# A change to a kernel

A Trainium2 kernel in raw Bass. Each change is traced through the code before it is run; then its result is given, and at the end why.

## The inputs

From the reference program:

~~~python
D_MODEL = 1024
BATCH = 1
SEQ = 256
DEPTH = 2
GRID_W = 64
RMS_EPS = 1e-6
LB_FLOOR = 1e-12
MASK_VALUE = -1e30
A_DK = 128
A_DV = A_DK
A_WIDTH = D_MODEL // 2
A_HEADS = A_WIDTH // A_DK
HGRN_CHUNK = 32
B_DH = 64
B_WIDTH = D_MODEL - A_WIDTH
B_HEADS = B_WIDTH // B_DH
NA_KR = 8
NA_KC = 16
C_CONFIGS = ((128, 1), (512, 4), (2048, 16))
C_GROUPS = len(C_CONFIGS)
C_DH = 64
C_WIDTH = D_MODEL // 2
C_HPG = C_WIDTH // C_DH
ATTN_BLOCK = 128
POOL_WINDOWS = (2, 4, 8, 16)
POOL_CH = D_MODEL - C_WIDTH
POOL_GC = POOL_CH // len(POOL_WINDOWS)
D_FF = ((8 * D_MODEL // 3 + 255) // 256) * 256
FFN_CONV = 3
EVEN_IN = 5 * A_WIDTH + 3 * B_WIDTH
ODD_IN = 3 * C_GROUPS * C_WIDTH + POOL_CH
MIX_W = D_MODEL
N_EVEN = (DEPTH + 1) // 2
N_ODD = DEPTH // 2
kernel_name = 'hybrid_hgrn2_natten_dilated_pool_encoder'
F32 = jnp.float32
_drawn_inputs = setup_inputs
def setup_inputs(seed: int = 0) -> dict:
    key = jax.random.key(seed)
    ks = jax.random.split(key, 20)
    nrm = lambda k, shape, s=1.0: s * jax.random.normal(k, shape, F32)
    return {
        'x': nrm(ks[0], (BATCH, SEQ, D_MODEL)),
        'c': nrm(ks[1], (BATCH, D_MODEL)),
        'ada_w': nrm(ks[2], (DEPTH, D_MODEL, 6 * D_MODEL), 0.5 * D_MODEL ** -0.5),
        'ada_b': nrm(ks[3], (DEPTH, 6 * D_MODEL), 0.02),
        'norm_mix_g': 1.0 + nrm(ks[4], (DEPTH, D_MODEL), 0.1),
        'norm_ffn_g': 1.0 + nrm(ks[5], (DEPTH, D_MODEL), 0.1),
        'even_w_in': nrm(ks[6], (N_EVEN, D_MODEL, EVEN_IN), D_MODEL ** -0.5),
        'even_w_out': nrm(ks[7], (N_EVEN, MIX_W, D_MODEL), MIX_W ** -0.5),
        'hgrn_lb_logits': nrm(ks[8], (N_EVEN, A_WIDTH)),
        'hgrn_norm_g': 1.0 + nrm(ks[9], (N_EVEN, A_DV), 0.1),
        'na_rpb': nrm(ks[10], (N_EVEN, B_HEADS, 2 * NA_KR - 1, 2 * NA_KC - 1), 0.1),
        'odd_w_in': nrm(ks[11], (N_ODD, D_MODEL, ODD_IN), D_MODEL ** -0.5),
        'odd_w_out': nrm(ks[12], (N_ODD, MIX_W, D_MODEL), MIX_W ** -0.5),
        'pool_w': nrm(ks[13], (N_ODD, len(POOL_WINDOWS), POOL_GC, POOL_GC), POOL_GC ** -0.5),
        'pool_scale': 1.0 + nrm(ks[14], (N_ODD, POOL_CH), 0.1),
        'ffn_w_up': nrm(ks[15], (DEPTH, D_MODEL, 2 * D_FF), D_MODEL ** -0.5),
        'ffn_conv_w': nrm(ks[16], (DEPTH, FFN_CONV, D_FF), FFN_CONV ** -0.5),
        'ffn_conv_b': nrm(ks[17], (DEPTH, D_FF), 0.02),
        'ffn_w_down': nrm(ks[18], (DEPTH, D_FF, D_MODEL), D_FF ** -0.5),
        'final_norm_g': 1.0 + nrm(ks[19], (D_MODEL,), 0.1),
    }
def setup_inputs(seed=0):
    import zlib
    import numpy as np
    out = dict(_drawn_inputs(seed))
    spreads = {}
    factors = {'hgrn_norm_g': 3.635, 'na_rpb': 8.0, 'pool_scale': 3.041, 'ffn_conv_b': 8.0}
    for name, (base, spread) in spreads.items():
        noise = np.random.default_rng([zlib.crc32(name.encode()), seed]).standard_normal(out[name].shape)
        drawn = base * np.exp(spread * noise) if base else spread * noise
        out[name] = __import__('jax').numpy.asarray(drawn.astype(out[name].dtype))
    for name, factor in factors.items():
        out[name] = (out[name] * factor).astype(out[name].dtype)
    return out
~~~

## The kernel

This version passes the check below. Parts that the changes do not touch are left out, as marked.

~~~python
from contextlib import ExitStack
from functools import partial
import numpy as np
import concourse.bass as bass
from concourse import mybir
ALU = mybir.AluOpType
ACT = mybir.ActivationFunctionType
AX_X = mybir.AxisListType.X
F32 = mybir.dt.float32
F32R = mybir.dt.float32r
I32 = mybir.dt.int32
P = 128
D = 1024
T = 256
KT = D // P
TT = T // P
# ... lines 17 to 20 left out
FT = D_FF // P
GRID_W, NA_KR, NA_KC = 64, 8, 16
NA_HEADS, DH = 8, 64
# ... lines 24 to 27 left out
SCALE = DH ** -0.5
UNIT = 2048
RAW = 4
SPLIT = 2
EI, EO, UP0, DN0, OI, OO, UP1, DN1, UNITS = (0, 16, 20, 42, 53, 73, 77, 99, 110)
N_EI, N_EO, N_UP, N_DN, N_OI, N_OO = 16, 4, FT, FT // 2, 20, 4
ADA1, ADA2, ADA3, ADA4, ADAS = 8, 32, 56, 80, 88
ADA1_POOL = 20
ODD = (0, 2, 4, 6, 8, 10, 12, 14, 16, 18, 19, 1, 3, 5, 7, 9, 11, 13, 15, 17)
FIRST_HEADS, POOL_UNITS, LAST_SCORES = 9, 11, 17
BESIDE = {9: (0,), 10: (1,), 11: (2,), 12: (3,), 13: (4,), 14: (5,), 15: (6,), 16: (7,), 18: (8,), 19: (9, 10)}
BESIDE_ENDS = 11
LATE_TILES = (1, 2, 1, 2, 1, 2, 1, 2, 1, 1, 1, 1, 1, 1, 1, 1, 1, 1, 1, 1)
LAST_TILES = tuple(range(4, 20, 2))
LEVELS = (1, 2, 4, 8, 16, 32, 64, 128)
GLA_STEPS = 1 + len(LEVELS)
GLA_DONE = 2 * GLA_STEPS - 1
# ... lines 45 to 50 stand in the diff
C_PICK = C_EPS + 1
C_HMEAN = C_PICK + 63
C_NAT = C_HMEAN + P
C_LVL = C_NAT + GRID_W
C_FLIP = C_LVL + (SMALL - 1) * SB
C_DIST = C_FLIP + P
C_INV = C_DIST + TT * ROW
C_ALL = C_INV + 4 * T
V_C, V_ADAB = 0, 8
V_NMIX, V_NFFN, V_FIN, V_PSC, V_LB, V_HG, V_CB = 104, 120, 136, 144, 148, 152, 153
V_CW = 197
V_ALL = V_CW + 2 * 3 * FT
NORM_AT = (0, 11, 19, 30)
ADDED = 5
# ... lines 65 to 100 left out
def encoder(nc, x, c, ada_w, ada_b, norm_mix_g, norm_ffn_g, even_w_in, even_w_out, hgrn_lb_logits, hgrn_norm_g,
            na_rpb, odd_w_in, odd_w_out, pool_w, pool_scale, ffn_w_up, ffn_conv_w, ffn_conv_b, ffn_w_down,
            final_norm_g, consts_in, out):
    with ExitStack() as ctx:
        place = [(nc.sbuf_base + 63) // 64 * 64]
        def at(name, shape, dt, offset):
            return nc.alloc_sbuf_tensor_at(name, shape, dt, offset=offset)
        def sb(name, shape, dt=F32):
            n = 4
            for s in shape[1:]:
                n *= s
            t = at(name, shape, dt, place[0])
            place[0] += (n + 63) // 64 * 64
            return t
        def sem(name):
            return ctx.enter_context(nc.semaphore(name))
        w_raw = sb("w_raw", [P, RAW, UNIT])
        at_w = place[0]
        w_hi = sb("w_hi", [P, SPLIT, UNIT], F32R)
        w_lo = sb("w_lo", [P, SPLIT, UNIT], F32R)
        ada_raw = sb("ada_raw", [P, 2, 1024])
        mod_acc = sb("mod_acc", [P, 4096])
        xT = sb("xT", [P, KT, T])
        work = sb("work", [P, KT, T])
        consts = sb("consts", [P, C_ALL])
        vecs = sb("vecs", [P, V_ALL])
        cact = sb("cact", [P, KT])
        mods = sb("mods", [P, 2, 48])
# ... lines 129 to 137 stand in the diff
        h_hi = sb("h_hi", [P, KT, T], F32R)
        h_lo = sb("h_lo", [P, KT, T], F32R)
        arena = place[0]
        assert arena + 69 * 1024 <= nc.sbuf_usable_end, (arena, nc.sbuf_usable_end)
        K = 1024
        squared = [at(f"squared{n}", [P, KT, T], F32, arena + first * K) for n, first in enumerate((40, 60, 60, 60, 60))]
        ada_first = [at(f"ada_first{k}", [P, 2048], F32, arena + 8 * k * K)[:] for k in range(5)]
        ada_first += [ada_raw[:].rearrange("p s n -> p (s n)"), mod_acc[:, 2048:4096],
                      work[:].rearrange("p k t -> p (k t)")]
        x_tok = at("x_tok", [P, TT, D], F32, arena + 40 * K)
        rows_a = at("rows_a", [104, P], F32, arena + 48 * K)
        rows_b = at("rows_b", [93, P], F32, arena + 49 * K)
        rows_c = at("rows_c", [3 * FT, 2, P], F32, arena + 50 * K)
        RPB_RUN = 5 * (2 * NA_KC - 1) + GRID_W
        nflip = at("nflip", [P, NA_HEADS, 224], F32, arena + 56 * K)
# ... lines 153 to 160 stand in the diff
        own_k = at("own_k", [P, A_HEADS * T], F32, h_at + 4 * K)[:]
        o_sq = at("o_sq", [P, A_HEADS * T], F32, arena + 44 * K)[:]
        o_rms = at("o_rms", [P, A_HEADS * T], F32, h_at + 8 * K)[:]
        hid_hi = at("hid_hi", [P, FT, T], F32R, arena)
        hid_lo = at("hid_lo", [P, FT, T], F32R, arena + 22 * K)
        conv = at("conv", [P, 2, T], F32, arena + 44 * K)
        gated = at("gated", [P, 2, T], F32, arena + 46 * K)
        hid = at("hid", [P, 2, T], F32, arena + 48 * K)
        zo = at("zo", [P, N_OI, 512], F32, arena)
        wrap_hi = at("wrap_hi", [P, KT, 2 * 64], F32R, arena + 40 * K)
        wrap_lo = at("wrap_lo", [P, KT, 2 * 64], F32R, arena + 44 * K)
        cpt = at("cpt", [P, 2, ROW], F32, arena + 48 * K)
        ctok = at("ctok", [P, 2, P], F32, arena + 51 * K)
        PADW = T + 16
        pu = at("pu", [P, 4, PADW], F32, arena + 52 * K)
        s2 = at("s2", [P, 4, PADW], F32, arena + 52 * K + 4352)
        s4 = at("s4", [P, 3, PADW], F32, arena + 52 * K + 2 * 4352)
        s8 = at("s8", [P, 2, PADW], F32, arena + 52 * K + 2 * 4352 + 3264)
        pmean = at("pmean", [P, 4, T], F32, arena + 52 * K)
# ... lines 180 to 186 left out
        acc = ctx.enter_context(nc.psum_tensor("acc", [P, 2, 512], F32))
        big = ctx.enter_context(nc.psum_tensor("big", [P, 4, 512], F32))
        aux = ctx.enter_context(nc.psum_tensor("aux", [P, 2, 512], F32))
        diag_banks = [aux[:, 0], aux[:, 1], acc[:, 0], acc[:, 1]]
        ident = consts[:, C_ID:C_ID + P]
# ... lines 192 to 217 left out
        z_evicted, x_updated, dve_chain = sem("z_evicted"), sem("x_updated"), sem("dve_chain")
# ... lines 219 to 221 left out
        scored, shifted, exp_done, turned, probs_kept, attended, out_taken, out_turned, out_placed = (
            sem("scored"), sem("shifted"), sem("exp_done"), sem("turned"), sem("probs_kept"), sem("attended"),
            sem("out_taken"), sem("out_turned"), sem("out_placed"))
# ... lines 225 to 233 left out
        y_turned, y_copied = sem("y_turned"), [[sem(f"y_copied{t}{half}") for half in (0, 1)] for t in range(TT)]
# ... lines 235 to 256 left out
        def _(sp):
# ... lines 258 to 273 left out
            def load(i, n, src, halves_of="k"):
# ... lines 275 to 277 left out
                if halves_of == "k":
                    k = src.shape[1]
                    dst = w_raw[:, slot, :].rearrange("p (k n) -> p k n", k=k)
                    for part in (slice(0, k // 2), slice(k // 2, k)):
                        sp.dma_start(dst[:, part, :], src[:, part, :]).then_inc(w_landed[slot], 16)
                else:
                    dst = w_raw[:, slot, :].rearrange("p (k h n) -> p k h n", k=KT, h=2)
                    for h in (0, 1):
                        sp.dma_start(dst[:, :, h, :], src[:, :, h, :]).then_inc(w_landed[slot], 16)
# ... lines 287 to 339 left out
            for half in (0, 1):
                for t in range(TT):
                    cols = slice(half * 512, (half + 1) * 512)
# ... lines 343 to 346 left out
        def _(pool):
# ... lines 348 to 362 left out
            def link(ins):
                done[0] += 1
                ins.then_inc(pool_step, 1)
                pool.wait_ge(pool_step, done[0])
# ... lines 367 to 378 left out
            for h in range(A_HEADS):
                cols = slice(h * T, (h + 1) * T)
# ... lines 381 to 383 left out
            pool.tensor_tensor(qk[:, 2, :], qT, fT[0], ALU.mult).then_inc(gates_ready, 1)
            pool.wait_ge(z_evicted, N_EI)
            pool.tensor_tensor(own_k, qk[:, 0, :], qk[:, 3, :], ALU.add).then_inc(own_ready, 1)
# ... lines 387 to 390 left out
            def add_squares(idx, base):
                for k in range(1, ADDED):
# ... lines 393 to 395 left out
                    pool.tensor_tensor(squared[idx][:, 0, :], squared[idx][:, 0, :], squared[idx][:, k, :],
                                       ALU.add).then_inc(sq_summed, 1)
            add_squares(2, 0)
            pool.wait_ge(z_evicted, N_EI + POOL_UNITS)
# ... lines 400 to 423 left out
        def _(act):
            def split_hi(i, n, parts=(0, 1)):
                if isinstance(i, int) and n >= UNITS:
                    return
                if not isinstance(i, int) or n >= SPLIT:
                    act.wait_ge(w_used, i * 4 + n - SPLIT + 1)
                act.wait_ge(w_landed[n % RAW], (i + n // RAW + 1) * 32)
                for half in parts:
                    part = slice(half * UNIT // 2, (half + 1) * UNIT // 2)
                    nc.scalar.activation(w_hi[:, n % SPLIT, part], w_raw[:, n % RAW, part], ACT.Copy).then_inc(s_hi, 1)
# ... lines 434 to 440 left out
            def rms(idx):
                act.wait_ge(norm_sum, idx + 1)
                nc.scalar.activation(rstd[:], aux[:, 0, 0:T], ACT.Sqrt, bias=consts[:, C_EPS:C_EPS + 1]).then_inc(
                    rms_ready, 1)
            def norm(idx, shift):
                for k in range(KT):
                    act.wait_ge(norm_mul, idx * KT + k + 1)
                    nc.scalar.activation(h_hi[:, k, :], work[:, k, :], ACT.Identity,
                                         bias=shift[:, k:k + 1]).then_inc(h_hi_ready, 1)
# ... lines 450 to 452 left out
            nc.scalar.activation(vecs[:, 0:V_ALL], aux[:, 0, 0:V_ALL], ACT.Copy).then_inc(vecs_ready, 1)
            act.wait_ge(vecs_ready, 1)
            nc.scalar.activation(cact[:], vecs[:, V_C:V_C + KT], ACT.Silu).then_inc(cact_ready, 1)
            for b in range(4):
                act.wait_ge(x_turned, b + 1)
                nc.scalar.activation(xT[:, 2 * b:2 * b + 2, :].rearrange("p k t -> p (k t)"), big[:, b, :],
                                     ACT.Copy).then_inc(x_ready, 1)
# ... lines 460 to 465 left out
            def in_step(first, zbuf, scale):
                def step(i, n):
                    act.wait_ge(w_used, i * 4 + n + 1)
                    to = zbuf[:, bass.ds(i * 4 + (n - first), 1), :].rearrange("p u n -> p (u n)")
                    nc.scalar.activation(to, acc[:, (n - first) % 2, :], ACT.Copy, scale=scale).then_inc(z_evicted, 1)
                    if isinstance(i, int) and n + SPLIT in (EO, EO + 1):
                        return
                    split_hi(i, n + SPLIT)
                return step
            stream(act, EI, 12, 4, in_step(EI, ze, 1.0))
            act.wait_ge(lb_diff, 1)
            nc.scalar.activation(lbt[:, 1, :], lbt[:, 0, :], ACT.Exp).then_inc(lb_exp, 1)
            act.wait_ge(z_evicted, 10)
            for n in range(EI + 12, EI + N_EI):
                in_step(EI, ze, 1.0)(0, n)
                d = n - EI - 12
                if d == 0:
                    act.wait_ge(bias_kept, NA_HEADS)
                if d < 2:
                    nc.scalar.activation(qk[:, 3 * d, :], fT[d], ACT.Sigmoid, scale=-1.0).then_inc(gate_act, 1)
                    act.wait_ge(gate_act, 2 * d + 1)
# ... lines 487 to 516 stand in the diff
            nc.scalar.activation(diag[:], diag_banks[0].rearrange("p (b q) -> p b q", q=SB), ACT.Copy).then_inc(diag_taken, 1)
            act.wait_ge(out_placed, STEPS // 2)
            nc.scalar.activation(h_hi[:, 4:8, :], work[:, 4:8, :], ACT.Copy).then_inc(h_hi_ready, 1)
            act.wait_ge(gla_done, GLA_DONE - 2)
            flat = att[:].rearrange("p h t n -> p h (t n)")
            for row, col in ((0, SB), (0, 7 * SB), (SB, 0), (SB, 6 * SB)):
                nc.scalar.activation(flat[row:row + SB, :, col:col + SB], big[row:row + SB, :, col:col + SB], ACT.Copy)
            act.wait_ge(gla_done, GLA_DONE)
            nc.scalar.activation(flat[:, 0:2, P:T + P], aux[:, 0, :].rearrange("p (h n) -> p h n", h=2), ACT.Copy).then_inc(att_copied, 1)
            for b in (0, 1):
                act.wait_ge(gla_out, b + 1)
                nc.scalar.activation(work[:, 2 * b:2 * b + 2, :].rearrange("p k t -> p (k t)"), big[:, b, :],
                                     ACT.Copy).then_inc(gla_sq, 1)
                nc.scalar.activation(o_sq[:, b * 512:(b + 1) * 512], big[:, b, :], ACT.Square).then_inc(gla_sq, 1)
            for b in (0, 1):
                act.wait_ge(gla_mean, b + 1)
                nc.scalar.activation(o_rms[:, b * 512:(b + 1) * 512], aux[:, b, :], ACT.Sqrt,
                                     bias=consts[:, C_EPS:C_EPS + 1]).then_inc(gla_rms, 1)
            for b in (0, 1):
                act.wait_ge(gla_normed, b + 1)
                nc.scalar.activation(h_hi[:, 2 * b:2 * b + 2, :], work[:, 2 * b:2 * b + 2, :], ACT.Copy).then_inc(h_hi_ready, 1)
# ... lines 538 to 549 left out
            def ffn(l, first_up, first_down, idx):
                norm(idx, mods[:, l, 24:32])
                def up_step(i, n):
# ... lines 553 to 558 left out
                    nc.scalar.activation(conv[:, a, :], acc[:, a, 0:T], ACT.Identity,
                                         bias=vecs[:, bass.ds(i * 4 + (V_CB + l * FT + u), 1)],
# ... lines 561 to 567 left out
                    nc.scalar.activation(hid_hi[:, bass.ds(i * 4 + u, 1), :].rearrange("p u n -> p (u n)"),
                                         hid[:, a, :], ACT.Copy).then_inc(hid_hi_ready, 1)
# ... lines 570 to 579 left out
            def dilated(s):
                base, r = STEPS, s - 2
                if 0 <= r < STEPS:
                    act.wait_ge(turned, base + r + 1)
                    if r >= 2:
                        act.wait_ge(attended, base + r - 1)
                    nc.scalar.activation(cpt[:, r % 2, :], aux[:, r % 2, 0:ROW], ACT.Copy).then_inc(probs_kept, 1)
                if s < STEPS:
                    act.wait_ge(shifted, base + s + 1)
                    nc.scalar.activation(cs[s % 4], cs[s % 4], ACT.Exp, bias=stat[:, s % 4, 1:2],
                                         accum_out=stat[:, s % 4, 2:3]).then_inc(exp_done, 1)
                if s >= 5 and s % 2:
                    j = (s - 5) // 2
                    act.wait_ge(out_turned, base // 2 + j + 1)
                    nc.scalar.activation(by_residue(work[:, j // 2, :])[:, 2 * (j % 2):2 * (j % 2) + 2, :],
                                         big[:, 3, 0:P].rearrange("p (r b) -> p r b", r=2), ACT.Copy).then_inc(out_placed, 1)
            def odd_step(p):
                n, u, bank = OI + p, ODD[p], acc[:, p % 2, :]
                act.wait_ge(w_used, n + 1)
                if u < 14:
                    nc.scalar.activation(zo[:, u, :], bank, ACT.Copy, scale=SCALE if u < 6 else 1.0).then_inc(z_evicted, 1)
                elif u < 18:
                    for side in (0, 1):
                        lane = slice(64 * side, 64 * side + 64)
# ... lines 604 to 607 left out
                    ins.then_inc(z_evicted, 1)
                else:
                    nc.scalar.activation(zo[:, u, :].rearrange("p (g b r) -> p g r b", g=2, r=RES),
                                         bank.rearrange("p (g r b) -> p g r b", g=2, r=RES), ACT.Copy).then_inc(z_evicted, 1)
                if p < N_OI - 1:
                    split_hi(0, n + SPLIT)
            for p in range(N_OI):
# ... lines 615 to 622 left out
                if p == 3:
                    act.wait_ge(h_lo_ready, NORM_AT[2] + KT)
                    for to, frm in ((wrap_hi, h_hi), (wrap_lo, h_lo)):
                        nc.scalar.activation(to[:, :, 0:64], frm[:, :, 3 * 64:4 * 64].bitcast(F32),
                                             ACT.Copy).then_inc(wrapped, 1)
                        nc.scalar.activation(to[:, :, 64:128], frm[:, :, 0:64].bitcast(F32), ACT.Copy).then_inc(wrapped, 1)
            act.wait_ge(pool_taken, 4)
            nc.scalar.activation(h_hi[:, 4:8, :], work[:, 4:8, :], ACT.Copy).then_inc(h_hi_ready, 1)
            for s in range(BESIDE_ENDS, STEPS + 4):
# ... lines 632 to 636 left out
                if s in (12, STEPS + 3):
                    half = 0 if s == 12 else 1
                    act.wait_ge(out_placed, STEPS // 2 + 4 * (half + 1))
                    nc.scalar.activation(h_hi[:, 2 * half:2 * half + 2, :], work[:, 2 * half:2 * half + 2, :],
                                         ACT.Copy).then_inc(h_hi_ready, 1)
# ... lines 642 to 645 left out
            nc.scalar.activation(rstd[:, 0:TT], big[:, 1, 0:TT], ACT.Sqrt, bias=consts[:, C_EPS:C_EPS + 1]).then_inc(rms_ready, 1)
# ... lines 647 to 652 left out
        def _(dve):
            chained = [0]
            def link(ins):
                chained[0] += 1
                ins.then_inc(dve_chain, 1)
                dve.wait_ge(dve_chain, chained[0])
            def split_lo(i, n, parts=(0, 1)):
                if isinstance(i, int) and n >= UNITS:
                    return
                for half in parts:
                    part = slice(half * UNIT // 2, (half + 1) * UNIT // 2)
                    dve.wait_ge(s_hi, i * 8 + 2 * n + half + 1)
                    dve.tensor_tensor(w_lo[:, n % SPLIT, part], w_raw[:, n % RAW, part],
                                      w_hi[:, n % SPLIT, part].bitcast(F32), ALU.subtract).then_inc(s_lo, 1)
            def add_tile(k, q, slot, i2, t2, landed=ada_landed, before=ADA1, apart=0):
# ... lines 668 to 672 left out
                dve.scalar_tensor_tensor(out=sums, in0=ada_raw[:, slot, :], scalar=cact[:, bass.ds(k, 1)], in1=sums,
                                         op0=ALU.mult, op1=ALU.add).then_inc(ada_used, 1)
            def keep_mods(e, count, bank):
                dve.wait_ge(mod_gathered, e + 1)
                dve.tensor_copy(mod_rows[0:count, :], bank[0:count, 0:P]).then_inc(mod_kept, 1)
            def take_mods(e, l, first, count, bank):
                dve.wait_ge(mod_summed, e + 1)
                at = 48 * l + first
                cols = slice(V_ADAB + at, V_ADAB + at + count)
                dve.tensor_tensor(mods[:].rearrange("p l n -> p (l n)")[:, at:at + count], bank[:, P:P + count],
                                  vecs[:, cols], ALU.add).then_inc(mod_ready, 1)
                dve.wait_ge(mod_ready, e + 1)
            def make_gain(idx, l, first, v):
                dve.scalar_tensor_tensor(out=gain[:, idx, :], in0=mods[:, l, first:first + KT], scalar=1.0,
                                         in1=vecs[:, v:v + KT], op0=ALU.add, op1=ALU.mult).then_inc(gain_ready, 1)
            def reciprocal_rms(idx):
                dve.wait_ge(rms_ready, idx + 1)
                dve.reciprocal(rstd[:], rstd[:]).then_inc(rstd_ready, 1)
                dve.wait_ge(rstd_ready, idx + 1)
            LAG = 2
            def norm(idx, shift, order=lambda a: (a, a)):
# ... lines 694 to 696 left out
                for step in range(KT + LAG):
                    if step < KT:
                        dve.scalar_tensor_tensor(out=order(work[:, step, :])[0], in0=order(xT[:, step, :])[1],
                                                 scalar=gain[:, idx, step:step + 1], in1=order(rstd[:])[1], op0=ALU.mult,
                                                 op1=ALU.mult).then_inc(norm_mul, 1)
# ... lines 702 to 714 left out
            for k in range(KT):
                dve.wait_ge(first_landed[k], 16)
                if k == 0:
                    dve.tensor_scalar(sums, ada_first[k], cact[:, 0:1], None, ALU.mult).then_inc(ada_used, 1)
                else:
                    dve.wait_ge(ada_used, k)
                    dve.scalar_tensor_tensor(out=sums, in0=ada_first[k], scalar=cact[:, k:k + 1], in1=sums,
                                             op0=ALU.mult, op1=ALU.add).then_inc(ada_used, 1)
# ... lines 723 to 732 left out
            def add_first(tile):
                pooled = tile < ADA1_POOL
                add_tile(tile % KT, tile // KT, tile % 2, 0, (ADA1 + tile) // 2, ada_landed if pooled else rest_landed,
                         ADA1 if pooled else ADA1 + ADA1_POOL)
# ... lines 737 to 744 left out
            def keep_bias(first, last):
                for b in range(first, last):
                    dve.wait_ge(bias_turned, b + 1)
                    mask = consts[:, C_NAT:C_NAT + GRID_W].unsqueeze(1).to_broadcast([P, 6, GRID_W])
                    dve.tensor_tensor(nbias[:, b], big[:, b % 4, 0:6 * GRID_W].rearrange("p (e c) -> p e c", c=GRID_W), mask,
                                      ALU.add).then_inc(bias_kept, 1)
            stream(dve, EI, 8, 4, in_loop)
            in_step(EI + 8, (8, 9))
            in_step(EI + 9, (10, 11))
            dve.wait_ge(s_const, 16)
            keep_bias(0, 4)
            in_step(EI + 10, (12, 13))
            in_step(EI + 11, (14, 15))
            keep_bias(4, NA_HEADS)
            for n, tiles in ((12, (16, 17)), (13, (18,)), (14, (19,)), (15, ())):
                in_step(EI + n, tiles)
            dve.wait_ge(lb_exp, 1)
            link(dve.reciprocal(lbt[:, 2, :], lbt[:, 1, :]))
            link(dve.tensor_tensor(lbt[:, 3, :], lbt[:, 1, :], lbt[:, 2, :], ALU.mult))
# ... lines 764 to 808 stand in the diff
                dve.wait_ge(diag_taken, s)
                col = C_LVL + (s - 1) * SB
                mask = consts[:, col:col + SB].bitcast(I32).unsqueeze(1).to_broadcast([P, A_HEADS * TT, SB])
                dve.copy_predicated(diag[:], mask, src).then_inc(diag_taken, 1)
            dve.wait_ge(own_ready, 1)
            for n in range(len(LEVELS) - 1):
                if n < len(LEVELS) - 2:
                    pairs = tot[n].rearrange("p (b two) -> p b two", two=2)
                    link(dve.tensor_tensor(tot[n + 1], pairs[:, :, 0], pairs[:, :, 1], ALU.mult))
                for c in (0, 1):
                    dve.wait_ge(gla_done, 2 * (n + 1) + c)
                    grow(dve, 2, 1, n, c)
                    grow(dve, 0, 0, n, c).then_inc(gla_grown, 1)
                if n:
                    take_diag(n)
            dve.wait_ge(diag_taken, SMALL)
            for q in range(P // SB):
                rows = slice(SB * q, SB * (q + 1))
# ... lines 827 to 830 left out
            dve.tensor_copy(att[:, 2:4].rearrange("p h t n -> p h (t n)")[:, :, P:T + P],
                            aux[:, 1, :].rearrange("p (h n) -> p h n", h=2)).then_inc(att_ready, 1)
# ... lines 833 to 836 left out
            def head_pair(b):
# ... lines 838 to 846 left out
                dve.tensor_tensor(o, o, gT[:, part], ALU.mult).then_inc(gla_normed, 1)
# ... lines 848 to 850 left out
            def out_projection(l, first):
                sq = squared[1 + 2 * l]
                for n in range(first, first + N_EO):
                    last = n == first + N_EO - 1
                    if n >= first + 2:
# ... lines 856 to 859 left out
                        dve.tensor_tensor(sq[:, 0:2, :], sq[:, 0:2, :], sq[:, k:k + 2, :], ALU.add).then_inc(sq_added, 1)
                    for g in (0, 1):
                        k, bank = 2 * (n - first) + g, (n - first + (g if last else 0)) % 2
# ... lines 863 to 866 left out
                        dve.scalar_tensor_tensor(out=xT[:, k, :], in0=acc[:, bank, g * T:(g + 1) * T],
                                                 scalar=mods[:, l, 16 + k:17 + k], in1=xT[:, k, :], op0=ALU.mult,
                                                 op1=ALU.add).then_inc(x_updated, 1)
# ... lines 870 to 886 left out
            def ffn(l, first_up, first_down, idx):
# ... lines 888 to 891 left out
                def up_step(adding):
                    def step(i, n):
# ... lines 894 to 898 left out
                        dve.scalar_tensor_tensor(out=conv[:, a, 1:T], in0=acc[:, a, 0:T - 1], scalar=tap(0),
                                                 in1=conv[:, a, 1:T], op0=ALU.mult, op1=ALU.add).then_inc(conv_taps, 1)
                        dve.wait_ge(conv_taps, nu * 2 + 1)
                        dve.scalar_tensor_tensor(out=conv[:, a, 0:T - 1], in0=acc[:, a, 1:T], scalar=tap(2),
                                                 in1=conv[:, a, 0:T - 1], op0=ALU.mult, op1=ALU.add).then_inc(conv_taps, 1)
                        split_lo(i, n + SPLIT, (0,))
                        dve.wait_ge(silu_ready, nu + 1)
                        dve.tensor_tensor(hid[:, a, :], gated[:, a, :], acc[:, a, T:2 * T], ALU.mult).then_inc(hid_ready, 1)
# ... lines 907 to 938 left out
                for k in range(KT):
# ... lines 940 to 944 left out
                    dve.scalar_tensor_tensor(out=xT[:, k, :], in0=summed,
                                             scalar=mods[:, l, 40 + k:41 + k], in1=xT[:, k, :], op0=ALU.mult,
                                             op1=ALU.add).then_inc(x_updated, 1)
# ... lines 948 to 994 left out
            dve.reciprocal(rstd[:, 0:TT], rstd[:, 0:TT]).then_inc(rstd_ready, 1)
            dve.wait_ge(rstd_ready, 5)
            for half, bank in ((0, acc[:, 1, :]), (1, big[:, 0, :])):
                dve.wait_ge(y_turned, half + 1)
                dve.tensor_scalar(y_tok[:, 1, half * 512:(half + 1) * 512], bank, rstd[:, 1:2], None,
                                  ALU.mult).then_inc(y_copied[1][half], 1)
        @block.tensor
        def _(pe):
# ... lines 1003 to 1010 left out
            def feature_major(n, a, h_from=None, order=range(KT), per=1, beside=()):
                steps = [(k, g) for k in order for g in (0, 1)] if h_from is not None else \
                    [(k, g) for g in (0, 1) for k in range(KT)]
                for count, (k, g) in enumerate(steps):
                    if h_from is not None and count % (2 * per) == 0:
                        pe.wait_ge(h_lo_ready, h_from + count // (2 * per) + 1)
                    cols = slice(k * 256 + g * P, k * 256 + (g + 1) * P)
# ... lines 1018 to 1023 left out
            def token_major(n, a, order=None, beside=()):
                for t in range(TT):
                    for k in range(KT):
                        cols = slice(k * 256, (k + 1) * 256)
# ... lines 1028 to 1047 left out
            def norm_sum_of(idx, first=0, last=KT):
                for k in range(first, last):
                    pe.wait_ge(norm_sq, KT * idx + k + 1)
                    ins = pe.matmul(aux[:, 0, 0:T], mean_w, squared[idx][:, k, :], start=(k == 0), stop=(k == KT - 1),
                                    skip_group_check=True)
                if last == KT:
                    ins.then_inc(norm_sum, 1)
            def norm_sum_down(idx, base):
                rest = list(range(ADDED, KT))
                for n, k in enumerate(rest[:-1] + [0] + rest[-1:]):
# ... lines 1058 to 1061 left out
                    ins = pe.matmul(aux[:, 0, 0:T], mean_w, squared[idx][:, k, :], start=(n == 0), stop=(n == len(rest)),
                                    skip_group_check=True)
                ins.then_inc(norm_sum, 1)
            def norm_sum_of_sums(idx, l):
                pe.wait_ge(sq_added, 2 * l + 2)
                for n, k in enumerate((0, 1, KT - 2, KT - 1)):
                    pe.wait_ge(norm_sq, KT * idx + k + 1)
                    ins = pe.matmul(aux[:, 0, 0:T], mean_w, squared[idx][:, k, :], start=(n == 0), stop=(n == 3),
                                    skip_group_check=True)
                ins.then_inc(norm_sum, 1)
            def last_of(n, a):
                for g in (0, 1):
                    if g:
                        pe.wait_ge(x_updated, (KT if n < OO else 3 * KT) - 2)
                    for k in range(KT):
                        cols = slice(k * 256 + g * P, k * 256 + (g + 1) * P)
# ... lines 1078 to 1092 left out
            def mod_turn(e, count, bank):
                pe.wait_ge(mod_kept, e + 1)
                pe.transpose(bank[:, P:P + count], mod_rows[0:count, :], ident[0:count, 0:count]).then_inc(mod_summed, 1)
# ... lines 1096 to 1111 left out
            mod_sum(0, ADA1, 16, aux[:, 1])
            mod_turn(0, 16, aux[:, 1])
            units(EI, EI, 6, feature_major, z_evicted, 0, h_from=NORM_AT[0])
            units(EI, EI + 6, 2, token_major, z_evicted, 0)
            def turn_bias(first, last):
                for b in range(first, last):
                    if b >= 4:
                        pe.wait_ge(bias_kept, b - 3)
                    run = nflip[:, b, :]
                    windows = bass.AP(run.tensor, run.offset, [run.ap[0], [2 * NA_KC - 1, 6], [1, GRID_W]])
                    pe.matmul(big[:, b % 4, 0:6 * GRID_W], consts[:, C_FLIP:C_FLIP + P], windows, start=True,
                              stop=True).then_inc(bias_turned, 1)
            units(EI, EI + 8, 2, feature_major, z_evicted, 0)
            pe.wait_ge(s_const, 16)
            pe.wait_ge(s_bias, 16 * 2)
            turn_bias(0, 4)
            units(EI, EI + 10, 2, feature_major, z_evicted, 0)
# ... lines 1129 to 1177 stand in the diff
            pe.wait_ge(gates_ready, 1)
            for s in range(GLA_STEPS):
                h = LEVELS[s - 1]
                for c in (0, 1):
                    if s >= 2:
# ... lines 1183 to 1190 stand in the diff
                        if s < SMALL:
                            for b in range(T // SB):
                                tok = hd * T + b * SB
                                row, col = (b % 2) * SB, (hd * TT + b // 2) * SB
                                to = diag_banks[s % 4][row:row + SB, col:col + SB]
                                if s == 0:
                                    ins = pe.matmul(to, own_k[:, tok:tok + SB], qT[:, tok:tok + SB], start=True, stop=True,
                                                    skip_group_check=True)
                                    continue
                                for side, k, q in ((1, 0, 2), (0, 3, 1)):
                                    ins = pe.matmul(side_of(to, h, side), qk[:, k, tok:tok + SB],
                                                    side_of(qk[:, q, tok:tok + SB], h, side), start=True, stop=True,
                                                    skip_group_check=True)
                            continue
                        for b in range(T // (2 * h)):
                            for d in (0, 1):
# ... lines 1207 to 1212 left out
                                ins = pe.matmul(to, flat[:, k0:k0 + h], flat[:, q0:q0 + h], start=True, stop=True,
                                                skip_group_check=True)
# ... lines 1215 to 1233 left out
            def head_mean(b):
                pe.wait_ge(gla_sq, 2 * b + 2)
                pe.matmul(aux[:, b, :], hmean_w, o_sq[:, b * 512:(b + 1) * 512], start=True, stop=True).then_inc(
                    gla_mean, 1)
            def part_of(n, u, ks, ready, first=False, last=False):
                split_ready(0, 2, n)
                pe.wait_ge(h_lo_ready, ready)
                for count, k in enumerate(ks):
                    for g in (0, 1):
                        cols = slice(k * 256 + g * P, k * 256 + (g + 1) * P)
# ... lines 1244 to 1259 left out
            def ffn(l, first_up, first_down, idx):
                norm_sum_of_sums(idx, l)
                units(first_up, first_up, N_UP, feature_major, hid_ready, l * FT, h_from=NORM_AT[idx])
                def down_unit(i, n):
# ... lines 1264 to 1269 left out
                    for kk, g in order:
                        hk = bass.ds(i * 4 + (2 * u + kk), 1)
                        hh = [a[:, hk, :].rearrange("p u n -> p (u n)") for a in (hid_hi, hid_lo)]
                        cols = slice(kk * D + g * P, kk * D + (g + 1) * P)
# ... lines 1274 to 1320 left out
            def dilated(s):
                base = STEPS
                if s < STEPS and s % 2 == 0:
                    if s == 8:
                        pe.wait_ge(z_evicted, N_EI + LAST_SCORES)
                        pe.wait_ge(pool_taken, 4)
                    if s >= 2:
                        pe.wait_ge(shifted, base + s)
# ... lines 1329 to 1376 left out
            def half_of(u, ks, ready, first):
                n = OO + u
                split_ready(0, 2, n)
                for count, k in enumerate(ks):
                    if k % 2 == 0:
                        pe.wait_ge(h_lo_ready, ready[k // 2])
                    for g in (0, 1):
                        cols = slice(k * 256 + g * P, k * 256 + (g + 1) * P)
# ... lines 1385 to 1450 left out
~~~

## The check

Each version is built for the chip and then run in the instruction-level simulator with its race detector on. The run must end, and the outputs must be finite and agree with the reference within bounds. A version can fail by a data race, a semaphore race, a deadlock, NaN or inf, wrong values, a read of memory that it has not written, or a refusal by the build. The simulator fills memory that was never written with NaN and refuses most reads of bytes that still belong to an earlier tile.

## Change 1, to the kernel above

~~~diff
--- before.py
+++ after.py
@@ -45,6 +45,7 @@
 SB = 64
 SMALL = 1 + LEVELS.index(SB)
 STEPS = 16
+PAIRS = STEPS // 2
 RES = 4
 ROW = T + 2 * T // RES
 C_ID, C_MEAN, C_EPS = 0, 128, 256
@@ -129,9 +130,11 @@
         gain = sb("gain", [P, 4, KT])
         rstd = sb("rstd", [P, T])
         lbt = sb("lbt", [P, 6, A_HEADS])
+        ntok = sb("ntok", [P, 2, P])
         mod_rows = sb("mod_rows", [32, P])
         table_sink = sb("table_sink", [P, 1])
         stat = sb("stat", [P, 4, 4])
+        pstat = sb("pstat", [P, 4, 3, 2])
         poolw = sb("poolw", [P, 4, P])
         place[0] += (64 - (place[0] - at_w)) % 128
         h_at = place[0]
@@ -153,8 +156,7 @@
         ze = at("ze", [P, N_EI, 512], F32, arena)
         nbias = at("nbias", [P, NA_HEADS, 6, GRID_W], F32, arena + 32 * K)
         ns = at("ns", [P, 4, T], F32, arena + 44 * K)
-        npt = at("npt", [P, 2, TT * P], F32, arena + 48 * K)
-        ntok = at("ntok", [P, 2, P], F32, arena + 50 * K)
+        npt = at("npt", [P, 2, 2, T], F32, arena + 48 * K)
         diag = at("diag", [P, A_HEADS * TT, SB], F32, arena + 20 * K)
         att = at("att", [P, A_HEADS, TT, T], F32, arena + 32 * K)
         qk = at("qk", [P, 4, A_HEADS * T], F32, arena + 52 * K)
@@ -487,30 +489,31 @@
                     nc.scalar.activation(fT[d], fT[d], ACT.Sigmoid).then_inc(gate_act, 1)
                 elif d == 2:
                     nc.scalar.activation(qT, qT, ACT.Silu).then_inc(gate_act, 1)
-            def attend(base, scores, kept, tokens, placed, beside=lambda s: None):
-                width = scores.shape[2]
-                for s in range(STEPS + 7):
-                    if s < STEPS:
-                        act.wait_ge(shifted, base + s + 1)
-                        nc.scalar.activation(scores[:, s % 4, :], scores[:, s % 4, :], ACT.Exp,
-                                             bias=stat[:, s % 4, 1:2], accum_out=stat[:, s % 4, 2:3]).then_inc(exp_done, 1)
-                    if 0 <= s - 2 < STEPS:
-                        r = s - 2
-                        act.wait_ge(turned, base + r + 1)
-                        if r >= 2:
-                            act.wait_ge(attended, base + r - 1)
-                        nc.scalar.activation(kept[:, r % 2, :], aux[:, r % 2, 0:width], ACT.Copy).then_inc(probs_kept, 1)
-                    if s >= 7 and (s - 6) % 2:
-                        j = (s - 6) // 2
-                        act.wait_ge(out_turned, base // 2 + j + 1)
-                        nc.scalar.activation(placed(j), tokens(big[:, 3, 0:P]), ACT.Copy).then_inc(out_placed, 1)
-                    beside(s)
-            def beside_heads(s):
-                if s in (8, 10):
-                    split_hi(0, EO, ((s - 8) // 2,))
-                if s in (12, 14):
-                    split_hi(0, EO + 1, ((s - 12) // 2,))
-            attend(0, ns, npt, lambda a: a, lambda j: work[:, 4 + j // 2, (j % 2) * P:(j % 2 + 1) * P], beside_heads)
+            def attend_even(p):
+                if p < PAIRS:
+                    act.wait_ge(shifted, 2 * p + 2)
+                    for b in (0, 1):
+                        nc.scalar.activation(ns[:, 2 * (p % 2) + b, :], ns[:, 2 * (p % 2) + b, :], ACT.Exp,
+                                             bias=pstat[:, p % 4, 0, b:b + 1], accum_out=pstat[:, p % 4, 1, b:b + 1]).then_inc(
+                            exp_done, 1)
+                if p in (4, 5):
+                    split_hi(0, EO, (p - 4,))
+                if p in (6, 7):
+                    split_hi(0, EO + 1, (p - 6,))
+                r = p - 1
+                if 0 <= r < PAIRS:
+                    act.wait_ge(turned, 2 * r + 2)
+                    if r >= 2:
+                        act.wait_ge(attended, 2 * r - 2)
+                    nc.scalar.activation(npt[:, r % 2].rearrange("p b k -> p (b k)"), aux[:, r % 2, :], ACT.Copy).then_inc(
+                        probs_kept, 2)
+                r = p - 3
+                if r >= 0:
+                    act.wait_ge(out_turned, r + 1)
+                    nc.scalar.activation(work[:, 4 + r // 2, (r % 2) * P:(r % 2 + 1) * P], acc[:, r % 2, P:2 * P],
+                                         ACT.Copy).then_inc(out_placed, 1)
+            for p in range(PAIRS + 3):
+                attend_even(p)
             nc.scalar.activation(gT, gT, ACT.Silu).then_inc(gate_act, 1)
             preload(ACT.Sqrt)
             act.wait_ge(gla_done, 1)
@@ -764,45 +767,48 @@
             link(dve.tensor_tensor(lbt[:, 0, :], lbt[:, 3, :], lbt[:, 3, :], ALU.subtract))
             dve.tensor_scalar(lbt[:, 4, :], lbt[:, 0, :], LB_FLOOR, None, ALU.max)
             dve.tensor_scalar(lbt[:, 5, :], lbt[:, 0, :], -1.0, 1.0, ALU.mult, ALU.add).then_inc(lb_ready, 1)
-            def attend(base, scores, tok, shift, beside=lambda s: None):
-                for s in range(STEPS + 4):
-                    if s >= 4:
-                        r = s - 4
-                        j = r // 2
-                        dve.wait_ge(exp_done, base + r + 1)
-                        link(dve.reciprocal(stat[:, r % 4, 3:4], stat[:, r % 4, 2:3]))
-                        dve.wait_ge(attended, base + r + 1)
-                        if r % 2 == 0 and j >= 2:
-                            dve.wait_ge(out_turned, base // 2 + j - 1)
-                        dve.tensor_scalar(tok[:, j % 2, (r % 2) * DH:(r % 2 + 1) * DH], acc[:, r % 2, 0:DH],
-                                          stat[:, r % 4, 3:4], None, ALU.mult).then_inc(out_taken, 1)
-                    if s < STEPS:
-                        dve.wait_ge(scored, base + s + 1)
-                        if s >= 4:
-                            dve.wait_ge(turned, base + s - 3)
-                        link(shift(s, 2 * (s // 4) + s % 2, s // 2 % 2))
-                        link(dve.tensor_reduce(stat[:, s % 4, 0:1], scores[:, s % 4, :], AX_X, ALU.max))
-                        dve.tensor_scalar(stat[:, s % 4, 1:2], stat[:, s % 4, 0:1], -1.0, None,
-                                          ALU.mult).then_inc(shifted, 1)
-                    beside(s)
-            def nat_shift(s, h, t):
-                e = 2 - 2 * t
-                return dve.scalar_tensor_tensor(out=ns[:, s % 4, :], in0=big[:, s % 3, 0:T], scalar=SCALE,
-                                                op0=ALU.mult, op1=ALU.add,
-                                                in1=nbias[:, h, e:e + 4, :].rearrange("p e c -> p (e c)"))
+            def mark(ins):
+                chained[0] += 1
+                ins.then_inc(dve_chain, 1)
+            def attend_even(p):
+                if p < PAIRS:
+                    a, h, e = p % 2, 2 * (p // 2), 2 - 2 * (p % 2)
+                    dve.wait_ge(scored, 2 * p + 2)
+                    if p >= 2:
+                        dve.wait_ge(turned, 2 * p - 2)
+                    for b in (0, 1):
+                        ins = dve.scalar_tensor_tensor(out=ns[:, 2 * a + b, :], in0=big[:, 2 * a + b, 0:T], scalar=SCALE,
+                                                       op0=ALU.mult, op1=ALU.add,
+                                                       in1=nbias[:, h + b, e:e + 4, :].rearrange("p e c -> p (e c)"))
+                        if b == 0:
+                            mark(ins)
+                    link(ins)
+                    dve.tensor_reduce(pstat[:, p % 4, 0, :], ns[:, 2 * a:2 * a + 2, :], AX_X, ALU.max, negate=True).then_inc(
+                        shifted, 2)
+                r = p - 2
+                if 0 <= r < PAIRS:
+                    dve.wait_ge(exp_done, 2 * r + 2)
+                    link(dve.reciprocal(pstat[:, r % 4, 2, :], pstat[:, r % 4, 1, :]))
+                    dve.wait_ge(attended, 2 * r + 2)
+                    if r >= 2:
+                        dve.wait_ge(out_turned, r - 1)
+                    for b in (0, 1):
+                        ins = dve.tensor_scalar(ntok[:, r % 2, b * DH:(b + 1) * DH], acc[:, r % 2, b * DH:(b + 1) * DH],
+                                                pstat[:, r % 4, 2, b:b + 1], None, ALU.mult)
+                    ins.then_inc(out_taken, 2)
             def dil_shift(s):
                 h, t = 2 * (s // 4) + s % 2, s // 2 % 2
                 col = C_DIST + t * ROW
                 return dve.scalar_tensor_tensor(out=cs[s % 4], in0=consts[:, col:col + ROW], scalar=-slope(0, h),
                                                 in1=big[:, s % 2, 0:ROW], op0=ALU.mult, op1=ALU.add)
-            def beside_heads(s):
-                if s in (1, 3, 5, 7):
-                    add_first(ADA1_POOL + s // 2)
-                if s in (10, 12):
-                    split_lo(0, EO, ((s - 10) // 2,))
-                if s in (14, 16):
-                    split_lo(0, EO + 1, ((s - 14) // 2,))
-            attend(0, ns, ntok, nat_shift, beside_heads)
+            for p in range(PAIRS + 2):
+                attend_even(p)
+                if p < 4:
+                    add_first(ADA1_POOL + p)
+                if p in (5, 6):
+                    split_lo(0, EO, (p - 5,))
+                if p in (7, 8):
+                    split_lo(0, EO + 1, (p - 7,))
             def take_diag(s):
                 dve.wait_ge(gla_done, 2 * s + 1)
                 src = diag_banks[s % 4].rearrange("p (b q) -> p b q", q=SB)
@@ -1129,49 +1135,48 @@
             turn_bias(4, NA_HEADS)
             units(EI, EI + 12, 2, feature_major, z_evicted, 0)
             units(EI, EI + 14, 2, token_major, z_evicted, 0)
-            def attend(base, width, scores_of, values_of, kept, tok, values_at, beside=lambda s: None):
-                for s in range(STEPS + 6):
-                    if s < STEPS:
-                        if s >= 3:
-                            pe.wait_ge(shifted, base + s - 2)
-                        scores_of(big[:, s % 3, :], 2 * (s // 4) + s % 2, s // 2 % 2).then_inc(scored, 1)
-                    beside(s)
-                    if 0 <= s - 2 < STEPS:
-                        r = s - 2
-                        pe.wait_ge(exp_done, base + r + 1)
-                        if r >= 2:
-                            pe.wait_ge(probs_kept, base + r - 1)
-                        for j in range(width // P):
-                            ins = pe.transpose(aux[:, r % 2, j * P:(j + 1) * P],
-                                               ns[:, r % 4, j * P:(j + 1) * P], ident)
-                        ins.then_inc(turned, 1)
-                    if 0 <= s - 3 < STEPS:
-                        r = s - 3
-                        if r == 0:
-                            pe.wait_ge(z_evicted, values_at)
-                        pe.wait_ge(probs_kept, base + r + 1)
-                        if r >= 2:
-                            pe.wait_ge(out_taken, base + r - 1)
-                        values_of(acc[:, r % 2, 0:DH], kept[:, r % 2, :], 2 * (r // 4) + r % 2,
-                                  r // 2 % 2).then_inc(attended, 1)
-                    if s >= 6 and s % 2 == 0:
-                        j = (s - 6) // 2
-                        pe.wait_ge(out_taken, base + 2 * j + 2)
-                        if j >= 1:
-                            pe.wait_ge(out_placed, base // 2 + j)
-                        pe.transpose(big[:, 3, 0:P], tok[:, j % 2, :], ident).then_inc(out_turned, 1)
-            def nat_scores(bank, h, t):
-                lane = slice((h % 2) * DH, (h % 2 + 1) * DH)
-                cols = (h // 2 % 2) * T
-                q = ze[lane, 10 + h // 4, cols + t * P:cols + (t + 1) * P]
-                return pe.matmul(bank[:, 0:T], q, ze[lane, 12 + h // 4, cols:cols + T], start=True, stop=True)
-            def nat_values(dst, probs, h, t):
-                for kt in range(TT):
-                    v = ze[:, 14 + h // 4, kt * T + (h % 4) * DH:kt * T + (h % 4 + 1) * DH]
-                    ins = pe.matmul(dst, probs[:, kt * P:(kt + 1) * P], v, start=(kt == 0), stop=(kt == TT - 1))
-                return ins
+            def attend_even(p):
+                if p < PAIRS:
+                    a, h, t = p % 2, 2 * (p // 2), p % 2
+                    if p >= 2:
+                        pe.wait_ge(shifted, 2 * p - 2)
+                    cols = (h // 2 % 2) * T
+                    for b in (0, 1):
+                        lane = slice(b * DH, (b + 1) * DH)
+                        ins = pe.matmul(big[:, 2 * a + b, 0:T], ze[lane, 10 + h // 4, cols + t * P:cols + (t + 1) * P],
+                                        ze[lane, 12 + h // 4, cols:cols + T], start=True, stop=True)
+                    ins.then_inc(scored, 2)
+                r = p - 1
+                if 0 <= r < PAIRS:
+                    pe.wait_ge(exp_done, 2 * r + 2)
+                    if r >= 2:
+                        pe.wait_ge(probs_kept, 2 * r - 2)
+                    for b in (0, 1):
+                        for kt in range(TT):
+                            ins = pe.transpose(aux[:, r % 2, b * T + kt * P:b * T + (kt + 1) * P],
+                                               ns[:, 2 * (r % 2) + b, kt * P:(kt + 1) * P], ident)
+                    ins.then_inc(turned, 2)
+                r = p - 2
+                if 0 <= r < PAIRS:
+                    if r == 0:
+                        pe.wait_ge(z_evicted, N_EI)
+                    pe.wait_ge(probs_kept, 2 * r + 2)
+                    if r >= 2:
+                        pe.wait_ge(out_placed, r - 1)
+                    h = 2 * (r // 2)
+                    for b in (0, 1):
+                        for kt in range(TT):
+                            v = ze[:, 14 + h // 4, kt * T + (h % 4 + b) * DH:kt * T + (h % 4 + b + 1) * DH]
+                            ins = pe.matmul(acc[:, r % 2, b * DH:(b + 1) * DH], npt[:, r % 2, b, kt * P:(kt + 1) * P], v,
+                                            start=b == 0 and kt == 0, stop=(kt == TT - 1), skip_group_check=True)
+                    ins.then_inc(attended, 2)
+                r = p - 3
+                if r >= 0:
+                    pe.wait_ge(out_taken, 2 * r + 2)
+                    pe.transpose(acc[:, r % 2, P:2 * P], ntok[:, r % 2, :], ident).then_inc(out_turned, 1)
             pe.wait_ge(z_evicted, 14)
-            attend(0, T, nat_scores, nat_values, npt, ntok, N_EI)
+            for p in range(PAIRS + 3):
+                attend_even(p)
             S = A_HEADS * T
             flat = qk[:].rearrange("p a n -> p (a n)")
             pe.wait_ge(own_ready, 1)
@@ -1183,8 +1188,8 @@
                         pe.wait_ge(gla_grown, 2 * (s - 2) + c + 1)
                     if s >= 4 and s < SMALL and c == 0:
                         pe.wait_ge(diag_taken, s - 3)
-                    if s == SMALL and c == 0:
-                        pe.wait_ge(out_placed, STEPS // 2)
+                    if s == 2 and c == 0:
+                        pe.wait_ge(out_placed, PAIRS)
                     if s == SMALL + 1 and c == 0:
                         pe.wait_ge(diag_taken, SMALL - 1)
                     for hd in (2 * c, 2 * c + 1):
~~~

### Trace

**Step 1. Hunks in order.**
- `PAIRS = 8`.
- `ntok` leaves the arena for its own `sb` place; `pstat [P,4,3,2]` is new.
- `npt` grows to `[P,2,2,T]` at arena+48K.
- ACT: the heads run as 8 pairs (exp on `ns`, copy `aux`→`npt`, copy `acc[:, r%2, P:2P]`→`work`).
- DVE: paired shift, `tensor_reduce(negate=True)`, paired reciprocal, two scalings into `ntok`; `add_first` and `split_lo` move to new trips.
- PE: paired scores in `big[0..3]`, four transposes per `aux` bank, values in `acc` columns 0:128, output transpose in `acc` columns 128:256.
- GLA: the `out_placed` wait moves from `s == SMALL` to `s == 2`.

**Step 2. Space.** The bytes from the `w_raw` start are: `w_raw` 32768, `w_hi`/`w_lo` 32768, `ada_raw` 8192, `mod_acc` 16384, `xT` and `work` 16384, `consts` 2816×4 = 11264, `vecs` 1344, `cact` 64, `mods` 384, `gain` 128, `rstd` 1024, `lbt` 128, `ntok` 1024, `mod_rows` 512, `table_sink` 64, `stat` 64, `pstat` 128, `poolw` 2048. That is 124672. Less 32768 it is 91904 = 718×128, so the pad is 64: 124736. `h_hi`/`h_lo` make 141120, and the 69 KiB arena makes 211776. The Trainium skill gives about 208 KiB usable, 212992. The margin is about 1,200 bytes, close but positive unless the builder reserves more; the exact `sbuf_base` is not printed.

**Step 3. Arena overlap.** `npt` is 2×2×256×4 = 4096 bytes, 48K to 52K. `ns` ends at 48K, `qk` starts at 52K, and `nbias` ends at 44K. The rows buffers at 48K to 51K belong to the start of the kernel. New ground is 51K to 52K; no printed buffer live in this phase lies there. Lines 180 to 186 are left out.

**Step 4. Indices.** Old step s = 2p+b gave head `2*(s//4)+s%2` = 2(p//2)+b and tile p%2. The new code has `h = 2*(p//2)`, `t = p%2`, lane b. For p=5: heads 4 and 5, tile 1, `ze` row 11, cols 0. Values use `(h%4 + b)*DH` in row 15. The placement `work[:, 4+r//2, (r%2)*P...]` equals the old j form. All agree.

**Step 5. Do the scores overwrite live banks of `big`?** At p=0 and p=1 all four banks are written, and `turn_bias` used them before. PE waits `z_evicted` 14; ACT evicts unit 13 only after `act.wait_ge(bias_kept, NA_HEADS)` at d=0. That closes the start. At p=4, `shifted` ≥ 6 means pairs 0 to 2 are reduced, and pair 2 was the last user of banks 0 and 1. The row tiles of b=0 and b=1 go to different banks, as required for concurrent row tiles.

**Step 6. `ns` and `pstat`.** DVE p=2 writes `ns` slots 0,1 after `turned` ≥ 2 (pair 0 transposed). At p=7, `turned` ≥ 12 covers pair 5. The same-engine read by `tensor_reduce` needs a wait: `mark(ins)` counts the first write, and `link(ins)` waits for both counts. Its output is `[P,2]` from `[P,2,T]`, with the result negated, hence the exp bias −max. Can `pstat[p%4,0]` still be read by exp of p−4? `turned` 2p−2 implies exp of p−2. The sums in slot 1 are rewritten by exp p after `shifted` 2p+2, when reciprocal p−4 has been waited by its `link`. Reciprocal to scaling is also linked.

**Step 7. `aux` and `npt`.** Transposes of r=2 wait `probs_kept` ≥ 2, so the copy of pair 0 has left bank 0. ACT's copy r=2 waits `attended` ≥ 2. At r=7 these are 12 and 12, covering pair 5. Four blocks b*T+kt*P fill 512 columns, one 2 KiB bank exactly, and flatten as `(b k)`.

**Step 8. `acc`, shared by values and output.** Does one `start` serve two heads? `start=b == 0 and kt == 0` clears the bits of the bank. Columns 64:128 then have clear bits, so b=1, kt=0 overwrites and kt=1 adds; `skip_group_check=True` is given. The Trainium skill names this idiom for disjoint columns. Were a later `start` to intervene, the sum would be lost; the output transpose into columns 128:256 comes only after `out_taken` ≥ 2r+2, when both sums are complete and read.

Bank conflicts: DVE reads of pair r finish before that transpose. ACT reads the transpose after `out_turned` r+1, and values of r+2 wait `out_placed` ≥ r+1. For r=2 that is 1, pair 0. First use waits `z_evicted` 16, so the projections have left `acc`.

**Step 9. `ntok`.** DVE r=2 waits `out_turned` ≥ 1, so slot 0 was transposed. The first scaling carries no increment; the second carries `out_taken` +2. DVE is strict FIFO, and the skill says the next unheld op starts after the pipe drains, so the last increment covers both.

**Step 10. Deadlock.** PE p=3: scores need `shifted` 4; transposes of 2 need `exp_done` 6 (ACT p=2, DVE p=2, `scored` 6); values of 1 need `probs_kept` 4 (ACT p=2); the output of 0 needs `out_taken` 2 (DVE p=2, `attended` 2 from PE p=2). ACT p=3 then gets `shifted` 8, `turned` 6, `out_turned` 1. PE p=4 values of 2 need `out_placed` 1, ACT p=3. Every wait points to earlier work. Tail: PE p=10 needs `out_taken` 16 from DVE p=9; ACT p=10 needs `out_turned` 8. No cycle. `split_hi(0, EO)` needs `w_used` 15, from units already issued; DVE's `split_lo` at p=5 needs ACT's p=4.

**Step 11. Counts.** Increments of 2 over 8 pairs give 16 for `scored`, `shifted`, `turned`, `probs_kept`, `attended`, `out_taken`; `exp_done` is 2×1×8; `out_turned` and `out_placed` end at 8. `dilated` with `base = STEPS` still fits. Each of these semaphores has one incrementing engine. The skill's key constraints give compute semaphores an increment of 1, and no limit of the encoding is printed; this is a residual risk of refusal.

**Step 12. GLA after the heads.** s=0 and s=1 write `aux`; PE has already waited `probs_kept` 16. s=2 and s=3 write `acc`, whose last ACT read is covered by `out_placed` ≥ 8 at `s == 2`. At s ≥ SMALL, `big` was last read under `shifted` 16, implied by `exp_done` 16. The removed wait on `big[3]` has no reader left.

**Step 13. Weighing.** No fault was found. The riskiest new access is the double use of an `acc` bank, closed by `pe.wait_ge(out_placed, r - 1)`, the `out_taken` wait and the moved GLA wait. The narrow SBUF margin, the +2 increments and `negate=True` remain as lesser doubts. The forecast is a pass.

Verdict before the run: it passes the check (chance of passing: 82 in 100).

### Result

The version passed the check. It also gave the right result on a Trainium2 chip.

## Why change 1 passed

A near version failed with a data race:

~~~text
RaceCondition: Single-core race (core 0)
WRITE(pstat_67) without proper synchronization with prior op READ(pstat_67) which is DVE instruction #106, but this WRITE is only synchronized with DVE instructions through #105.
Prior Instruction I-2344 : DVE Reciprocal wait:S[exp_done]>=2 out=[dt.float32@pstat_67_set+4:[[12, 128], [1, 2]]] in=[dt.float32@pstat_67_set+2:[[12, 128], [1, 2]]]  update:S[dve_chain]++1
[cut]
~~~

From that version to this one:

~~~diff
--- before.py
+++ after.py
@@ -135,5 +135,5 @@
         table_sink = sb("table_sink", [P, 1])
         stat = sb("stat", [P, 4, 4])
-        pstat = sb("pstat", [P, 2, 3, 2])
+        pstat = sb("pstat", [P, 4, 3, 2])
         poolw = sb("poolw", [P, 4, P])
         place[0] += (64 - (place[0] - at_w)) % 128
@@ -495,5 +495,5 @@
                     for b in (0, 1):
                         nc.scalar.activation(ns[:, 2 * (p % 2) + b, :], ns[:, 2 * (p % 2) + b, :], ACT.Exp,
-                                             bias=pstat[:, p % 2, 0, b:b + 1], accum_out=pstat[:, p % 2, 1, b:b + 1]).then_inc(
+                                             bias=pstat[:, p % 4, 0, b:b + 1], accum_out=pstat[:, p % 4, 1, b:b + 1]).then_inc(
                             exp_done, 1)
                 if p in (4, 5):
@@ -784,10 +784,10 @@
                             mark(ins)
                     link(ins)
-                    dve.tensor_reduce(pstat[:, a, 0, :], ns[:, 2 * a:2 * a + 2, :], AX_X, ALU.max, negate=True).then_inc(
+                    dve.tensor_reduce(pstat[:, p % 4, 0, :], ns[:, 2 * a:2 * a + 2, :], AX_X, ALU.max, negate=True).then_inc(
                         shifted, 2)
                 r = p - 2
                 if 0 <= r < PAIRS:
                     dve.wait_ge(exp_done, 2 * r + 2)
-                    link(dve.reciprocal(pstat[:, r % 2, 2, :], pstat[:, r % 2, 1, :]))
+                    link(dve.reciprocal(pstat[:, r % 4, 2, :], pstat[:, r % 4, 1, :]))
                     dve.wait_ge(attended, 2 * r + 2)
                     if r >= 2:
@@ -795,5 +795,5 @@
                     for b in (0, 1):
                         ins = dve.tensor_scalar(ntok[:, r % 2, b * DH:(b + 1) * DH], acc[:, r % 2, b * DH:(b + 1) * DH],
-                                                pstat[:, r % 2, 2, b:b + 1], None, ALU.mult)
+                                                pstat[:, r % 4, 2, b:b + 1], None, ALU.mult)
                     ins.then_inc(out_taken, 2)
             def dil_shift(s):
~~~

The tightest place is the sums in `pstat`. In each DVE trip the pair-`p` `tensor_reduce` raises `shifted` before `dve.reciprocal` reads the sums of `r = p - 2`. ACT waits only `act.wait_ge(shifted, 2 * p + 2)` before `accum_out` writes the sums of pair `p`.

In the near version, `[P, 2, 3, 2]` with `p % 2` puts pairs 0 and 2 in one slot. `shifted` 6 lets the exp of pair 2 start while the reciprocal of pair 0 may still be pending. The message names that reciprocal by `exp_done>=2`, as DVE #106. The writer is not named: likely the pair-2 exp on ACT, ordered only through #105, likely the pair-2 reduce.

Here `pstat = sb("pstat", [P, 4, 3, 2])` with `p % 4` makes pair `p - 4` the slot's last user. Its reciprocal stands in DVE trip `p - 2` and `link` waits for it, so it precedes the pair-`p` reduce and its `shifted`. For pair 4, `shifted` 10 comes two trips after the pair-0 reciprocal.

The rule, from the code and the message: a wait does not cover what the producer issues after that increment.

The trace in hindsight. The forecast was right. Step 6 decided it: "when reciprocal p−4 has been waited by its `link`" is the order that the near version lacked for its slot's last user, pair p−2. Step 13 ranked the `acc` bank as riskiest; the near run shows the `pstat` sums were a real one, already closed in step 6.

One reason in step 9 is false. It has the next unheld op start after the pipe drains, but the VectorE page says that an op that is not held starts earlier, so the drain does not order the two scalings. What is left of the argument is the queue's strict FIFO order, and the run accepted the single increment on the second scaling. The recount agrees: 211776 bytes against about 208 KiB leaves about 1,200; transposes fill 512 columns; `exp_done` reaches 16; pair 5 uses heads 4 and 5.

Steps 2 and 3 rested on an unprinted `sbuf_base` and left-out lines. The build settles the space, and the run settles that increments of 2 and `negate=True` are accepted; the chip run also gave the right result.

To carry over. When a pipelined loop is regrouped so that one engine's increment precedes its own read of an older slot, count slots against the pairs in flight at that increment. Check the other engine's `accum_out` write as well as the named input.
